# A change to a kernel

A Trainium2 kernel in Tile for eight cores. Each change is traced through the code before it is run; then its result is given, and at the end why.

## The inputs

From the reference program:

~~~python
D_MODEL = 2048
BATCH = 1
SEQ = 256
DEPTH = 1
N_ATTN_HEADS = 8
HEAD_DIM = 128
D_ATTN = N_ATTN_HEADS * HEAD_DIM
D_CONV = D_MODEL - D_ATTN
D_MIX = D_ATTN + D_CONV
D_IN = 3 * D_ATTN + 2 * D_CONV
DILATED_BRANCHES = ((128, 1), (512, 4), (2048, 16))
BLK = 128
CONV_WIDTH = 31
D_FF = ((-(-8 * D_MODEL // 3) + 255) // 256) * 256
D_PLE = 256
EPS = 1e-6
kernel_name = "hymba_dilated_attn_conformer_conv_hybrid"
_drawn_inputs = setup_float32
def setup_float32(seed: int = 0) -> dict:
    key = jax.random.key(0)
    ks = jax.random.split(key, 20)
    def nrm(k, shape, scale):
        return jax.random.normal(k, shape, jnp.float32) * scale
    def gain(k, n):
        return 1.0 + 0.02 * jax.random.normal(k, (DEPTH, n), jnp.float32)
    return {
        "x": nrm(ks[0], (BATCH, SEQ, D_MODEL), 1.0),
        "p": nrm(ks[1], (DEPTH, BATCH, SEQ, D_PLE), 1.0),
        "g_mix": gain(ks[2], D_MODEL),
        "w_in": nrm(ks[3], (DEPTH, D_MODEL, D_IN), D_MODEL ** -0.5),
        "w_dw": nrm(ks[4], (DEPTH, CONV_WIDTH, 1, D_CONV), CONV_WIDTH ** -0.5),
        "b_dw": nrm(ks[5], (DEPTH, D_CONV), 0.02),
        "g_conv_ln": gain(ks[6], D_CONV),
        "b_conv_ln": nrm(ks[7], (DEPTH, D_CONV), 0.02),
        "w_out": nrm(ks[8], (DEPTH, D_MIX, D_MODEL), D_MIX ** -0.5),
        "g_ffn": gain(ks[9], D_MODEL),
        "w_gate": nrm(ks[10], (DEPTH, D_MODEL, D_FF), D_MODEL ** -0.5),
        "w_up": nrm(ks[11], (DEPTH, D_MODEL, D_FF), D_MODEL ** -0.5),
        "w_down": nrm(ks[12], (DEPTH, D_FF, D_MODEL), D_FF ** -0.5),
        "g_ple": gain(ks[13], D_MODEL),
        "w_pgate": nrm(ks[14], (DEPTH, D_MODEL, D_MODEL), D_MODEL ** -0.5),
        "b_pgate": nrm(ks[15], (DEPTH, D_MODEL), 0.02),
        "w_ple": nrm(ks[16], (DEPTH, D_PLE, D_MODEL), D_PLE ** -0.5),
        "g_final": 1.0 + 0.02 * jax.random.normal(ks[17], (D_MODEL,), jnp.float32),
    }
def setup_float32(seed=0):
    import zlib
    import numpy as np
    out = dict(_drawn_inputs(seed))
    spreads = {}
    factors = {'g_mix': 5.547,
     'b_dw': 10.19,
     'g_conv_ln': 18.975,
     'b_conv_ln': 19.963,
     'g_ffn': 4.358,
     'g_ple': 64.0,
     'b_pgate': 64.0,
     'g_final': 8.0}
    for name, (base, spread) in spreads.items():
        noise = np.random.default_rng([zlib.crc32(name.encode()), seed]).standard_normal(out[name].shape)
        drawn = base * np.exp(spread * noise) if base else spread * noise
        out[name] = __import__('jax').numpy.asarray(drawn.astype(out[name].dtype))
    for name, factor in factors.items():
        out[name] = (out[name] * factor).astype(out[name].dtype)
    return out
def setup_inputs():
    return {k: jnp.asarray(v).astype(jnp.bfloat16) for k, v in setup_float32(0).items()}
~~~

## The kernel

This version passes the check below. Lines that stand in the diff are not repeated here, as marked.

~~~python
import numpy as np
import concourse.bass as bass
from concourse import mybir
AX = ("core_a", "core_b", "hbm")
BF = mybir.dt.bfloat16
F32 = mybir.dt.float32
ALU = mybir.AluOpType
# ... lines 8 to 13 stand in the diff
    return {
        "w_dw": (None, None, None, AX),
        "b_dw": (None, AX),
        "g_conv_ln": (None, AX),
        "b_conv_ln": (None, AX),
        "w_out": (None, None, AX),
        "g_ffn": (None, AX),
        "w_gate": (None, None, AX),
        "w_up": (None, None, AX),
        "w_down": (None, AX, None),
        "g_ple": (None, AX),
        "w_pgate": (None, None, AX),
        "b_pgate": (None, AX),
        "w_ple": (None, None, AX),
        "g_final": (AX,),
    }
def _mask_bias():
    q = np.arange(128)[:, None]
    def logcnt(dist):
        ok = dist >= 0
        cnt = (
            (ok & (dist <= 128)).astype(np.float64)
            + (ok & (dist % 4 == 0))
            + (ok & (dist % 16 == 0))
        )
        return np.where(cnt > 0, np.log(np.maximum(cnt, 1.0)), -1e30)
    diag = logcnt(q - np.arange(128)[None, :])
    prev = logcnt(q + 128 - np.arange(128)[None, :])
    return np.concatenate([prev, diag], axis=1).astype(np.float32)
def kernel(tc, ins, outs):
    nc = tc.nc
    E = mybir.EngineType
    mask_dram = nc.inline_tensor(_mask_bias(), name="attn_mask_bias")
    with (
        tc.sbuf_pool(name="sb", bufs=1) as sb,
        tc.psum_pool(name="ps", bufs=1) as ps,
    ):
        _body(tc, nc, ins, outs, sb, ps, mask_dram, E)
def _body(tc, nc, ins, outs, sb, ps, mask_dram, E):
    out = outs[0][0]
    def T(name, shape, dt=BF, **kw):
        return sb.tile(shape, dt, name=name, **kw)
    cnt = [0]
    def bank(n, shape, dt=F32):
        cnt[0] += 1
        return ps.tile(shape, dt, name=f"ps{cnt[0]}", tag=f"b{n}")
    dep_sync = lambda: mybir.DependencyInfo(
        mybir.DependencyClass.Sync, mybir.DependencyReason.DATA
    )
    def after(inst, *befores):
        for b in befores:
# ... lines 65 to 71 stand in the diff
    r_s1 = [T(f"r_s1{h}", [128, 8], F32) for h in range(2)]
    r_dn = [[T(f"r_dn{h}{ct}", [128, 8, 128]) for ct in range(2)] for h in range(2)]
    r_h2 = [[T(f"r_h2{h}{ct}", [128, 8, 128]) for ct in range(2)] for h in range(2)]
    r_s2 = [T(f"r_s2{h}", [128, 8], F32) for h in range(2)]
    r_h3 = [T(f"r_h3{h}", [128, 8, 256]) for h in range(2)]
    r_s3 = [T(f"r_s3{h}", [128, 8], F32) for h in range(2)]
    shared = [*r_st, *r_at, *r_cv, *r_h1, *r_s1, *r_dn[0], *r_dn[1], *r_h2[0], *r_h2[1], *r_s2, *r_h3, *r_s3]
    with (
        tc.manual_schedule(),
        tc.collective(
            replica_groups=GROUPS,
            shared_outs=[t[:] for t in shared],
            sems=len(shared),
        ) as cc,
    ):
        sem_of = {id(t): s for t, s in zip(shared, cc.sems)}
        def send(dst, src):
            d = dst[:]
            if len(d.shape) == 4:
                d = d.rearrange("p r a b -> p r (a b)")
            elif len(d.shape) == 2:
                d = d.unsqueeze(2)
            s = src
            if len(s.shape) == 3:
                s = s.rearrange("p a b -> p (a b)")
            inc = cc.remote_dma_broadcast_einops(
                d, s, remote_sem=sem_of[id(dst)], repeat="R p f -> S p R f"
            )
            cc.wait_inc(sem_of[id(dst)], inc, acquire=[dst[:]])
            return cc.last_trigger
        def exchange(dst, src):
            inc = cc.remote_dma_broadcast_einops(
                dst[:], src, remote_sem=sem_of[id(dst)], rearrange="R P S F -> S P R F"
            )
            cc.wait_inc(sem_of[id(dst)], inc, acquire=[dst[:]])
            return cc.last_trigger
        xs = T("xs", [128, 2, D], tag="s4")
        xv = ins["x"][0].rearrange("(h p) d -> p h d", p=128)
# ... lines 110 to 137 stand in the diff
        win = T("win", [128, 16, 640], tag="sw")
        wv = ins["w_in"][0].rearrange("(c p) n -> p c n", p=128)
        def load_win(j):
            for kh in range(2):
                nc.sync.dma_start(
                    out=win[:, kh * 8 : kh * 8 + 8, j * 128 : (j + 1) * 128],
                    in_=wv[:, kh * 8 : kh * 8 + 8, bass.ds(pid * 128 + 1024 * j, 128)],
                )
        mask = T("mask", [128, 256], F32, tag="t6")
        pp = T("pp", [128, 2, 256], tag="g1")
        wple = T("wple", [128, 2, 256], tag="g2")
        xr = T("xr", [128, 2, 256])
        wo = T("wo", [128, 16, 256], tag="s7")
        wov = ins["w_out"][0].rearrange("(c p) n -> p c n", p=128)
        load_win(3)
        load_win(4)
        load_win(0)
# ... lines 155 to 165 stand in the diff
        nc.tensor.transpose(ptg[:], vt0[:], idb[0:16, 0:16])
        nc.vector.tensor_copy(gm[:], ptg[:])
        wdw = vec[:, 0:31]
        bdw, glnv, blnv = vec[:, 31:32], vec[:, 32:33], vec[:, 33:34]
        gffn, gple = vec[:, 34:36], vec[:, 36:38]
        ss = T("ss", [128, 2], F32)
        junk = T("junk", [128, D], tag="s3")
        xT = T("xT", [128, 16, 256], tag="s5")
        tmp0 = T("tmp0", [128, 2], F32)
        rx = T("rx", [128, 2], F32)
        rrow = T("rrow", [128, 256], F32, tag="t7")
        dg = T("dg", [128, 256], F32, tag="t3")
# ... lines 178 to 192 stand in the diff
                    nc.tensor.transpose(pt[:, c, :], xs[:, h, (q * 8 + c) * 128 : (q * 8 + c + 1) * 128], idb[:])
                nc.vector.tensor_tensor(
                    out=xT[:, q * 8 : q * 8 + 8, h * 128 : (h + 1) * 128],
                    in0=pt[:],
# ... lines 197 to 223 stand in the diff
        def conv(h):
            pc = bank(h, [128, 128])
            for k in range(W):
                nc.tensor.matmul(pc[:], lhsT=diag[:, k, :], rhs=up[:, h * 128 + k : h * 128 + k + 128], start=k == 0, stop=k == W - 1)
# ... lines 228 to 292 stand in the diff
        def zv_mm(kh):
            for h in range(2):
                for c in range(kh * 8, kh * 8 + 8):
                    nc.tensor.matmul(
# ... lines 297 to 342 stand in the diff
        s1 = [T(f"s1{h}", [128, 1], F32) for h in range(2)]
        def out_conv(h):
            po = [bank((6, 7, 2, 3)[2 * h + ct], [128, 128]) for ct in range(2)]
            for ct in range(2):
                nc.tensor.matmul(po[ct][:], lhsT=xr[:, h, ct * 128 : (ct + 1) * 128], rhs=idb[:], start=True, stop=False)
                for r in range(8):
                    nc.tensor.matmul(po[ct][:], lhsT=wo[:, 8 + r, ct * 128 : (ct + 1) * 128], rhs=r_cv[h][:, r, :], start=False, stop=False)
            return po
        def out_attn(h, po):
            for ct in range(2):
# ... lines 353 to 365 stand in the diff
        tr_h1 = [send(r_h1[0], h1g[0][:])]
        tok_stats(0, 4, sq1[0], s1[0], r_s1[0])
        out_attn(1, poB)
        tr_h1.append(send(r_h1[1], h1g[1][:]))
        tok_stats(1, 5, sq1[1], s1[1], r_s1[1])
        for h, po in enumerate((poA, poB)):
            for ct in range(2):
                nc.scalar.copy(out=h1f[h][:, ct, :], in_=po[ct][:])
        pTp = bank(6, [128, 4, 128], BF)
        for kc in range(2):
            for h in range(2):
                nc.tensor.transpose(pTp[:, kc * 2 + h, :], pp[:, h, kc * 128 : (kc + 1) * 128], idb[:])
        ppT = T("ppT", [128, 4, 128], tag="g3")
        nc.scalar.copy(out=ppT[:], in_=pTp[:])
        ple5 = T("ple5", [128, 2, 256], F32)
        ppl = bank(7, [128, 2, 256])
        for h in range(2):
            for kc in range(2):
                nc.tensor.matmul(ppl[:, h, :], lhsT=ppT[:, kc * 2 + h, :], rhs=wple[:, kc, :], start=kc == 0, stop=kc == 1)
        nc.scalar.activation(out=ple5[:], in_=ppl[:], func=ACT.Copy, scale=0.5)
        wgu_ = [T(f"wgu{i}", [128, 2, 1472], tag=f"s{i}") for i in range(8)]
        wgu = lambda k, a, b: wgu_[k // 2][:, k % 2, a:b]
        wgv = ins["w_gate"][0].rearrange("(c p) n -> p c n", p=128)
        wuv = ins["w_up"][0].rearrange("(c p) n -> p c n", p=128)
        for kp in range(8):
# ... lines 391 to 398 stand in the diff
                    after(d, tr_h1[1])
        dwn = T("dwn", [128, 6, D], tag="sw")
# ... lines 401 to 406 stand in the diff
        r1row = [T(f"r1row{h}", [128, 128], F32) for h in range(2)]
# ... lines 408 to 414 stand in the diff
                return [
                    (t * 2 + i, lambda k, t=t, i=i: wgu(k, t * 768 + (2 * g + i) * 128, t * 768 + (2 * g + i + 1) * 128))
                    for t in range(2)
                    for i in range(2)
                ]
            return [
                (0, lambda k: wgu(k, 512, 640)),
                (1, lambda k: wgu(k, 768 + 512, 768 + 640)),
                (2, lambda k: wgu(k, 640, 768)),
            ]
        def gu_mm(h, ks, banks=(0, 1, 2)):
            for g in banks:
                for k in ks:
                    for n, (slot, w) in enumerate(acc_list(g)):
                        nc.tensor.matmul(
                            gub[h][g][:, slot, :], lhsT=w(k), rhs=r_h1[h][:, k // 2, k % 2, :],
                            start=k == 0 and n == 0, stop=k == 15, skip_group_check=True,
                        )
        act = [[None] * 4, [None] * 4]
        def gu_evac(h, g):
            b = gub[h][g]
            n = 2 if g < 2 else 1
            row = r1row[h][:].unsqueeze(1).to_broadcast([128, n, 128])
            gs = T(f"gs{h}{g}", [128, n, 128], F32, tag=f"g{2 * h + g}" if g < 2 else f"gs2{h}")
            us, tt, aa = (T(f"{nm}{h}{g}", [128, n, 128]) for nm in ("us", "tt", "aa"))
            ac = T(f"ac{h}{g}", [128, n, 128])
            nc.vector.tensor_tensor(out=gs[:], in0=b[:, 0:n, :], in1=row, op=ALU.mult)
            nc.scalar.activation(out=tt[:], in_=gs[:], func=ACT.Tanh, scale=0.5)
            nc.vector.tensor_tensor(out=us[:], in0=b[:, n : 2 * n, :], in1=row, op=ALU.mult)
            nc.vector.scalar_tensor_tensor(out=aa[:], in0=tt[:], scalar=1.0, in1=gs[:], op0=ALU.add, op1=ALU.mult)
            nc.vector.scalar_tensor_tensor(out=ac[:], in0=aa[:], scalar=0.5, in1=us[:], op0=ALU.mult, op1=ALU.mult)
# ... lines 446 to 457 stand in the diff
            row_bcast(pr1[:], [r1[h][:, 0:1]], dg1[h])
            nc.scalar.copy(out=r1row[h][:], in_=pr1[:])
        for h in range(2):
            tok_rstd(h, r_s1[h], r1t[h], r1[h])
        for kp in range(8):
            nc.gpsimd.tensor_copy(wgu_[kp][:, :, 704:768], wgu_[kp][:, :, 1408:1472])
        gu_mm(0, range(0, 4))
        gu_row(0)
        gu_mm(1, range(0, 2))
        gu_row(1)
        gu_mm(0, range(4, 6))
        gu_mm(1, range(2, 4))
        gu_mm(0, range(6, 8))
        gu_mm(1, range(4, 6))
        gu_mm(0, range(8, 10))
        gu_mm(1, range(6, 8))
        gu_mm(0, range(10, 16))
        for g in range(3):
            gu_evac(0, g)
        for g in range(3):
            gu_mm(1, range(8, 16), banks=(g,))
            gu_evac(1, g)
        wpg = [T(f"wpg{i}", [128, 8, 256], tag=f"s{i}") for i in range(2)]
        wpv = ins["w_pgate"][0].rearrange("(c p) n -> p c n", p=128)
        for kh in range(2):
            nc.sync.dma_start(out=wpg[kh][:], in_=wpv[:, kh * 8 : kh * 8 + 8, :])
        bpg = T("bpg", [128, 256])
        gfin = T("gfin", [128, 256])
        nc.sync.dma_start(out=bpg[:], in_=ins["b_pgate"][0:1, :].to_broadcast([128, 256]))
        nc.sync.dma_start(out=gfin[:], in_=ins["g_final"][:].unsqueeze(0).to_broadcast([128, 256]))
        h2f = [T(f"h2f{h}", [128, 2, 128], F32) for h in range(2)]
        h2g = [T(f"h2g{h}", [128, 2, 128]) for h in range(2)]
        sq2 = [T(f"sq2{h}", [128, 2, 128]) for h in range(2)]
        s2 = [T(f"s2{h}", [128, 1], F32) for h in range(2)]
        r2 = [T(f"r2{h}", [128, 1], F32) for h in range(2)]
        r2t = [T(f"r2t{h}", [128, 2], F32) for h in range(2)]
        dnS = [[T(f"dnS{h}{ct}", [128, 8, 128]) for ct in range(2)] for h in range(2)]
        def down(h, ct):
            for rh in range(2):
                pd = bank(((6, 7, 0, 1), (3, 4, 5, 6))[h][2 * ct + rh], [128, 4, 128])
# ... lines 498 to 507 stand in the diff
                    nc.vector.tensor_copy(dst, pd[:])
                else:
                    nc.scalar.copy(out=dst, in_=pd[:])
            exchange(r_dn[h][ct], dnS[h][ct][:])
        def combine(h):
            pc = bank(2 if h == 0 else 7, [128, 2, 128])
            for ct in range(2):
                for r in range(8):
# ... lines 516 to 522 stand in the diff
        ee = [T(f"ee{h}", [128, 256], F32, tag=f"t{2 + h}") for h in range(2)]
# ... lines 524 to 529 stand in the diff
        oo = [T(f"oo{h}", [128, 8, 256], tag=f"s{2 + h}") for h in range(2)]
        def pgate(h):
            ht = bank(2 + h, [128, 2, 128])
            for ct in range(2):
                nc.tensor.transpose(ht[:, ct, :], h2f[h][:, ct, :], idf[:])
            pg = bank(0 + h, [128, 256])
            for k in range(16):
                nc.tensor.matmul(pg[:], lhsT=r_h2[h][k // 8][:, k % 8, :], rhs=wpg[k % 8 // 4][:, (k * 2) % 8 + k // 8, :], start=k == 0, stop=k == 15)
            tok_rstd(h, r_s2[h], r2t[h], r2[h])
            nc.vector.scalar_tensor_tensor(out=lg[h][:], in0=pg[:], scalar=r2[h][:, 0:1], in1=bpg[:], op0=ALU.mult, op1=ALU.add)
# ... lines 540 to 549 stand in the diff
            nc.vector.tensor_scalar(out=oo[h][:, 0:5, :], in0=r_h3[h][:, 0:5, :], scalar1=r3[h][:, 0:1], scalar2=None, op0=ALU.mult)
            nc.scalar.activation(out=oo[h][:, 5:8, :], in_=r_h3[h][:, 5:8, :], func=ACT.Copy, scale=r3[h][:, 0:1])
            nc.sync.dma_start(out=ov[:, 0:5, :], in_=oo[h][:, 0:5, :])
            nc.scalar.dma_start(out=ov[:, 5:8, :], in_=oo[h][:, 5:8, :])
        down(0, 0)
        down(0, 1)
        down(1, 0)
        combine(0)
        tok_stats(0, 2, sq2[0], s2[0], r_s2[0])
        down(1, 1)
        pgate(0)
        combine(1)
        tok_stats(1, 4, sq2[1], s2[1], r_s2[1])
        pgate(1)
        final(0)
        final(1)
~~~

## The check

Each version is built for the chip and then run in the instruction-level simulator with its race detector on. The run must end, and the outputs must be finite and agree with the reference within bounds. A version can fail by a data race, a semaphore race, a deadlock, NaN or inf, wrong values, a read of memory that it has not written, or a refusal by the build. The simulator fills memory that was never written with NaN and refuses most reads of bytes that still belong to an earlier tile. Tile gives a tile its slot at its first write; tiles of one tag take their slots in the order in which the code first writes them, while other ready work may be reordered; a deadlock over slots is found when the kernel is built.

## Change 1, to the kernel above

~~~diff
--- before.py
+++ after.py
@@ -8,6 +8,7 @@
 ACT = mybir.ActivationFunctionType
 D = 2048
 EPS = 1e-6
+RD = float(D) ** -0.5
 W = 31
 GROUPS = [list(range(8))]
 def input_shard_spec():
@@ -65,7 +66,7 @@
             if b is not None:
                 tc.add_manual_dep(inst.ins, b.ins.name, dep_sync(), reason="order")
         return inst
-    r_st = [T(f"r_st{h}", [128, 8, 2], F32) for h in range(2)]
+    r_st = [T(f"r_st{h}", [128, 8, 3], F32) for h in range(2)]
     r_at = [T(f"r_at{h}", [128, 8, 128]) for h in range(2)]
     r_cv = [T(f"r_cv{h}", [128, 8, 128]) for h in range(2)]
     r_h1 = [T(f"r_h1{h}", [128, 8, 2, 128]) for h in range(2)]
@@ -110,28 +111,37 @@
         vt0 = T("vt0", [16, 128])
         vt = T("vt", [38, 128])
         nc.scalar.dma_start(out=vt0[:], in_=ins["g_mix"][0].rearrange("(c p) -> c p", p=128))
+        warm = T("warm", [128, 2], F32)
+        nc.vector.memset(warm[:, 0:1], 0.0)
+        nc.scalar.activation(out=warm[:, 1:2], in_=warm[:, 0:1], func=ACT.Tanh)
         for h in range(2):
             nc.sync.dma_start(out=xs[:, h, :], in_=xv[:, h, :])
-        nc.scalar.dma_start(out=vt[0:31, :], in_=ins["w_dw"][0, :, 0, :])
-        nc.scalar.dma_start(out=vt[31:32, :], in_=ins["b_dw"][:, :])
-        nc.scalar.dma_start(out=vt[32:33, :], in_=ins["g_conv_ln"][:, :])
-        nc.scalar.dma_start(out=vt[33:34, :], in_=ins["b_conv_ln"][:, :])
-        nc.scalar.dma_start(out=vt[34:36, :], in_=ins["g_ffn"][0].rearrange("(c p) -> c p", p=128))
-        nc.scalar.dma_start(out=vt[36:38, :], in_=ins["g_ple"][0].rearrange("(c p) -> c p", p=128))
         idb = T("idb", [128, 128])
         idf = T("idf", [128, 128], F32)
         onesf = T("onesf", [128, 128], F32)
         onesb = T("onesb", [128, 1])
+        cst = T("cst", [128, 2], F32)
         mhalf = T("mhalf", [128, 2], F32)
+        eps8 = T("eps8", [128, 3], F32)
         nc.gpsimd.memset(idb[:], 0.0)
         nc.gpsimd.affine_select(
             out=idb[:], in_=idb[:], compare_op=ALU.not_equal, fill=1.0, base=0,
             pattern=[[-1, 128]], channel_multiplier=1,
         )
+        nc.gpsimd.dma_start(out=vt[0:31, :], in_=ins["w_dw"][0, :, 0, :])
+        nc.gpsimd.dma_start(out=vt[31:32, :], in_=ins["b_dw"][:, :])
+        nc.gpsimd.dma_start(out=vt[32:33, :], in_=ins["g_conv_ln"][:, :])
+        nc.gpsimd.dma_start(out=vt[33:34, :], in_=ins["b_conv_ln"][:, :])
+        nc.gpsimd.dma_start(out=vt[34:36, :], in_=ins["g_ffn"][0].rearrange("(c p) -> c p", p=128))
+        nc.gpsimd.dma_start(out=vt[36:38, :], in_=ins["g_ple"][0].rearrange("(c p) -> c p", p=128))
         nc.vector.tensor_copy(idf[:], idb[:])
         nc.vector.memset(onesf[:], 1.0)
         nc.vector.memset(onesb[:], 1.0)
         nc.vector.memset(mhalf[:], -0.5)
+        nc.vector.memset(eps8[:, 0:2], 0.0)
+        nc.vector.memset(eps8[:, 2:3], EPS / 8)
+        nc.vector.memset(cst[:, 0:1], 1.0 / 1024)
+        nc.vector.memset(cst[:, 1:2], -1.0 / 1024)
         up = T("up", [128, 30 + 256])
         nc.gpsimd.memset(up[:, 0:30], 0.0)
         pid = nc.sync.partition_id()
@@ -155,11 +165,6 @@
         load_win(1)
         load_win(2)
         nc.sync.dma_start(out=mask[:], in_=mask_dram[:, :])
-        nc.sync.dma_start(out=xr[:], in_=xv[:, :, bass.ds(pid * 256, 256)])
-        for kh in (1, 0):
-            nc.sync.dma_start(out=wo[:, kh * 8 : kh * 8 + 8, :], in_=wov[:, kh * 8 : kh * 8 + 8, :])
-        nc.sync.dma_start(out=pp[:], in_=ins["p"][0, 0].rearrange("(h p) d -> p h d", p=128))
-        nc.sync.dma_start(out=wple[:], in_=ins["w_ple"][0].rearrange("(c p) n -> p c n", p=128))
         gm = T("gm", [128, 16], F32)
         vec = T("vec", [128, 38], F32)
         ptg = bank(4, [128, 16], BF)
@@ -178,15 +183,14 @@
         hw = T("hw", [128, W], F32)
         diag = T("diag", [128, W, 128], tag="s6")
         hg = T("hg", [128, 2], F32)
-        def rstd_from(dst, ssum, n, tmp):
-            nc.vector.tensor_scalar(out=tmp, in0=ssum, scalar1=1.0 / n, scalar2=EPS, op0=ALU.mult, op1=ALU.add)
-            nc.gpsimd.tensor_tensor(out=dst, in0=tmp, in1=mhalf[:, 0 : dst.shape[1]], op=ALU.pow)
+        def rstd_from(dst, ms):
+            nc.gpsimd.tensor_tensor(out=dst, in0=ms, in1=mhalf[:, 0 : dst.shape[1]], op=ALU.pow)
         def row_bcast(ps_ap, cols, dgt):
             for j, c in enumerate(cols):
                 nc.vector.tensor_scalar(out=dgt[:, j * 128 : (j + 1) * 128], in0=idf[:], scalar1=c, scalar2=None, op0=ALU.mult)
             nc.tensor.matmul(ps_ap, lhsT=onesf[:], rhs=dgt[:, 0 : 128 * len(cols)], start=True, stop=True)
         for h in range(2):
-            nc.scalar.activation(out=junk[:], in_=xs[:, h, :], func=ACT.Square, accum_out=ss[:, h : h + 1])
+            nc.scalar.activation(out=junk[:], in_=xs[:, h, :], func=ACT.Square, scale=RD, accum_out=ss[:, h : h + 1])
             for q in range(2):
                 pt = bank(h * 2 + q, [128, 8, 128], BF)
                 for c in range(8):
@@ -197,27 +201,23 @@
                     in1=gm[:, q * 8 : q * 8 + 8].unsqueeze(2).to_broadcast([128, 8, 128]),
                     op=ALU.mult,
                 )
-        ptv = bank(4, [128, 38], BF)
-        nc.tensor.transpose(ptv[:], vt[:], idb[0:38, 0:38])
-        nc.vector.tensor_copy(vec[:], ptv[:])
-        nc.vector.tensor_scalar(out=hw[:], in0=wdw, scalar1=0.5, scalar2=None, op0=ALU.mult)
-        nc.vector.tensor_scalar(out=hg[:], in0=vec[:, 32:34], scalar1=0.5, scalar2=None, op0=ALU.mult)
-        rstd_from(rx[:], ss[:], D, tmp0[:])
-        pr = bank(5, [128, 256])
-        row_bcast(pr[:], [rx[:, 0:1], rx[:, 1:2]], dg)
-        nc.scalar.copy(out=rrow[:], in_=pr[:])
-        for k in range(W):
-            if k % 2:
-                nc.vector.tensor_scalar(out=diag[:, k, :], in0=idb[:], scalar1=hw[:, k : k + 1], scalar2=None, op0=ALU.mult)
-            else:
-                nc.scalar.activation(out=diag[:, k, :], in_=idb[:], func=ACT.Copy, scale=hw[:, k : k + 1])
+            if h == 0:
+                ptv = bank(4, [128, 38], BF)
+                nc.tensor.transpose(ptv[:], vt[:], idb[0:38, 0:38])
+                nc.vector.tensor_copy(vec[:], ptv[:])
+                nc.vector.tensor_scalar(out=hw[:], in0=wdw, scalar1=0.5, scalar2=None, op0=ALU.mult)
+                nc.vector.tensor_scalar(out=hg[:], in0=vec[:, 32:34], scalar1=0.5, scalar2=None, op0=ALU.mult)
+        nc.vector.tensor_scalar(out=tmp0[:], in0=ss[:], scalar1=EPS, scalar2=None, op0=ALU.add)
+        rstd_from(rx[:], tmp0[:])
+        for j in range(2):
+            nc.vector.tensor_scalar(out=dg[:, j * 128 : (j + 1) * 128], in0=idf[:], scalar1=rx[:, j : j + 1], scalar2=None, op0=ALU.mult)
         def z_mm(z, j, ks=range(16)):
             for c in ks:
                 nc.tensor.matmul(z[:], lhsT=win[:, c, j * 128 : (j + 1) * 128], rhs=xT[:, c, :], start=c == 0, stop=c == 15)
         uc = [T(f"uc{h}", [128, 2, 128], F32) for h in range(2)]
-        st = [T(f"st{h}", [128, 2], F32) for h in range(2)]
-        tots = [T(f"tots{h}", [128, 2], F32) for h in range(2)]
-        lns = [T(f"lns{h}", [128, 6], F32) for h in range(2)]
+        st = [T(f"st{h}", [128, 3], F32) for h in range(2)]
+        tots = [T(f"tots{h}", [128, 3], F32) for h in range(2)]
+        lns = [T(f"lns{h}", [128, 2], F32) for h in range(2)]
         dgl = [T(f"dgl{h}", [128, 256], F32, tag=f"t{4 + h}") for h in range(2)]
         yc = [T(f"yc{h}", [128, 3, 128], F32) for h in range(2)]
         co = [T(f"co{h}", [128, 128]) for h in range(2)]
@@ -228,65 +228,91 @@
             nc.vector.tensor_scalar(out=uc[h][:, 0, :], in0=pc[:], scalar1=bdw, scalar2=None, op0=ALU.add)
             nc.scalar.activation(out=uc[h][:, 1, :], in_=pc[:], func=ACT.Square, bias=bdw)
         def conv_stats(h):
-            pst = bank(4 + h, [128, 2])
-            for j in range(2):
-                nc.tensor.matmul(pst[:, j : j + 1], lhsT=uc[h][:, j, :], rhs=onesf[:, 0:1], start=True, stop=True)
-            nc.vector.tensor_copy(st[h][:], pst[:])
-            send(r_st[h], st[h][:])
-        def conv_ln(h):
+            pst = bank(4 + h, [128, 3])
+            nc.tensor.matmul(pst[:, 0:2], lhsT=uc[h][:, 0, :], rhs=cst[:], start=True, stop=True)
+            nc.tensor.matmul(pst[:, 2:3], lhsT=uc[h][:, 1, :], rhs=cst[:, 0:1], start=True, stop=True)
+            nc.vector.tensor_tensor(out=st[h][:], in0=pst[:], in1=eps8[:], op=ALU.add)
+            return send(r_st[h], st[h][:])
+        def ln_a(h):
+            t, L = tots[h], lns[h]
             nc.vector.tensor_reduce(
-                out=tots[h][:], in_=r_st[h][:].rearrange("p r f -> p f r"), axis=mybir.AxisListType.X, op=ALU.add
-            )
-            L = lns[h]
-            nc.vector.tensor_scalar(out=L[:, 0:2], in0=tots[h][:], scalar1=1.0 / 1024, scalar2=None, op0=ALU.mult)
-            nc.vector.tensor_tensor(out=L[:, 2:3], in0=L[:, 0:1], in1=L[:, 0:1], op=ALU.mult)
+                out=t[:], in_=r_st[h][:].rearrange("p r f -> p f r"), axis=mybir.AxisListType.X, op=ALU.add
+            )
             nc.vector.scalar_tensor_tensor(
-                out=L[:, 3:4], in0=L[:, 1:2], scalar=EPS, in1=L[:, 2:3], op0=ALU.add, op1=ALU.subtract
-            )
-            nc.gpsimd.tensor_tensor(out=L[:, 4:5], in0=L[:, 3:4], in1=mhalf[:, 0:1], op=ALU.pow)
-            nc.vector.tensor_tensor(out=L[:, 5:6], in0=L[:, 0:1], in1=L[:, 4:5], op=ALU.mult)
-            pl = bank(0 + h, [128, 256])
-            row_bcast(pl[:], [L[:, 4:5], L[:, 5:6]], dgl[h])
+                out=L[:, 0:1], in0=t[:, 0:1], scalar=t[:, 1:2], in1=t[:, 2:3], op0=ALU.mult, op1=ALU.add
+            )
+            rstd_from(L[:, 1:2], L[:, 0:1])
+            plm = bank(0 + h, [128, 128])
+            row_bcast(plm[:], [t[:, 0:1]], dgl[h])
+            return plm
+        def ln_b(h, plm):
+            y, d2 = yc[h], dgl[h][:, 128:256]
+            nc.vector.tensor_tensor(out=y[:, 0, :], in0=uc[h][:, 0, :], in1=plm[:], op=ALU.subtract)
+            nc.vector.tensor_scalar(out=d2, in0=idf[:], scalar1=lns[h][:, 1:2], scalar2=None, op0=ALU.mult)
+            plr = bank(4 + h, [128, 128])
+            nc.tensor.matmul(plr[:], lhsT=onesf[:], rhs=d2, start=True, stop=True)
+            return plr
+        def ln_c(h, plr):
             y = yc[h]
-            nc.vector.tensor_tensor(out=y[:, 0, :], in0=uc[h][:, 0, :], in1=pl[:, 0:128], op=ALU.mult)
-            nc.vector.tensor_tensor(out=y[:, 1, :], in0=y[:, 0, :], in1=pl[:, 128:256], op=ALU.subtract)
+            nc.vector.tensor_tensor(out=y[:, 1, :], in0=y[:, 0, :], in1=plr[:], op=ALU.mult)
+            nc.scalar.activation(out=y[:, 2, :], in_=y[:, 1, :], func=ACT.Tanh, scale=hg[:, 0:1], bias=hg[:, 1:2])
             nc.vector.tensor_scalar(
                 out=y[:, 0, :], in0=y[:, 1, :], scalar1=hg[:, 0:1], scalar2=hg[:, 1:2], op0=ALU.mult, op1=ALU.add
             )
-            nc.scalar.activation(out=y[:, 2, :], in_=y[:, 0, :], func=ACT.Tanh)
             nc.vector.scalar_tensor_tensor(
                 out=co[h][:], in0=y[:, 2, :], scalar=1.0, in1=y[:, 0, :], op0=ALU.add, op1=ALU.mult
             )
             return send(r_cv[h], co[h][:])
+        def load_out_weights():
+            after(nc.sync.dma_start(out=xr[:], in_=xv[:, :, bass.ds(pid * 256, 256)]), tr_st[0])
+            for kh in (1, 0):
+                d = nc.sync.dma_start(out=wo[:, kh * 8 : kh * 8 + 8, :], in_=wov[:, kh * 8 : kh * 8 + 8, :])
+                if kh == 0:
+                    after(d, tr_st[1])
+            after(nc.sync.dma_start(out=pp[:], in_=ins["p"][0, 0].rearrange("(h p) d -> p h d", p=128)), tr_cv[0])
+            nc.sync.dma_start(out=wple[:], in_=ins["w_ple"][0].rearrange("(c p) n -> p c n", p=128))
         zcv = bank(6, [128, 256])
         z_mm(zcv, 3)
+        pr = bank(5, [128, 256])
+        nc.tensor.matmul(pr[:], lhsT=onesf[:], rhs=dg[:], start=True, stop=True)
+        zcg = bank(7, [128, 256])
+        z_mm(zcg, 4)
+        for k in range(W):
+            if k == 14:
+                nc.scalar.copy(out=rrow[:], in_=pr[:])
+            if k % 2:
+                nc.vector.tensor_scalar(out=diag[:, k, :], in0=idb[:], scalar1=hw[:, k : k + 1], scalar2=None, op0=ALU.mult)
+            else:
+                nc.scalar.activation(out=diag[:, k, :], in_=idb[:], func=ACT.Copy, scale=hw[:, k : k + 1])
         cvs = T("cvs", [128, 256], F32, tag="t1")
         nc.vector.tensor_tensor(out=cvs[:], in0=zcv[:], in1=rrow[:], op=ALU.mult)
-        zcg = bank(7, [128, 256])
-        z_mm(zcg, 4)
         cgs = T("cgs", [128, 256], F32, tag="t0")
         tg = T("tg", [128, 256], F32, tag="t2")
         for h in range(2):
             sl = slice(h * 128, (h + 1) * 128)
             nc.vector.tensor_tensor(out=cgs[:, sl], in0=zcg[:, sl], in1=rrow[:, sl], op=ALU.mult)
             nc.scalar.activation(out=tg[:, sl], in_=cgs[:, sl], func=ACT.Tanh, scale=0.5)
+        for h in range(2):
+            sl = slice(h * 128, (h + 1) * 128)
             nc.vector.scalar_tensor_tensor(
                 out=up[:, 30 + h * 128 : 30 + (h + 1) * 128], in0=tg[:, sl], scalar=1.0, in1=cvs[:, sl],
                 op0=ALU.add, op1=ALU.mult,
             )
-        conv(0)
         qT = T("qT", [128, 256])
         kT = T("kT", [128, 256])
         zq = bank(2, [128, 256])
         z_mm(zq, 0, range(0, 8))
-        conv_stats(0)
+        conv(0)
         z_mm(zq, 0, range(8, 16))
+        tr_st = [conv_stats(0)]
         nc.vector.scalar_tensor_tensor(out=qT[:], in0=zq[:], scalar=128.0**-0.5, in1=rrow[:], op0=ALU.mult, op1=ALU.mult)
         conv(1)
         zk = bank(3, [128, 256])
         z_mm(zk, 1, range(0, 8))
-        conv_stats(1)
+        tr_st.append(conv_stats(1))
+        plm0 = ln_a(0)
         z_mm(zk, 1, range(8, 16))
+        plr0 = ln_b(0, plm0)
         nc.vector.tensor_tensor(out=kT[:], in0=zk[:], in1=rrow[:], op=ALU.mult)
         vv = T("vv", [128, 2, 128])
         zv = [bank(6, [128, 128]), bank(7, [128, 128])]
@@ -297,46 +323,55 @@
                         zv[h][:], lhsT=xT[:, c, h * 128 : (h + 1) * 128], rhs=win[:, c, 256:384],
                         start=c == 0, stop=c == 15,
                     )
-        zv_mm(0)
+        tr_cv = [ln_c(0, plr0)]
         sA = bank(2, [128, 128])
         sB = bank(3, [128, 256])
+        zv_mm(0)
         nc.tensor.matmul(sA[:], lhsT=qT[:, 0:128], rhs=kT[:, 0:128], start=True, stop=True)
         nc.tensor.matmul(sB[:], lhsT=qT[:, 128:256], rhs=kT[:, :], start=True, stop=True)
-        conv_ln(0)
-        zv_mm(1)
         sm = [T("smA", [128, 128], F32, tag="g4"), T("smB", [128, 256], F32, tag="g0")]
         pe_ = [T("peA", [128, 128]), T("peB", [128, 256])]
         pn = [T("pnA", [128, 128]), T("pnB", [128, 256])]
         mx, nmx, den, rden = (T(n, [128, 2], F32) for n in ("mx", "nmx", "den", "rden"))
-        for h, s_ in enumerate((sA, sB)):
+        def softmax_a(h):
             mk = mask[:, 128:256] if h == 0 else mask[:, :]
             nc.vector.tensor_tensor_reduce(
-                out=sm[h][:], in0=s_[:], in1=mk, scale=1.0, scalar=-3.0e38,
+                out=sm[h][:], in0=(sA, sB)[h][:], in1=mk, scale=1.0, scalar=-3.0e38,
                 op0=ALU.add, op1=ALU.max, accum_out=mx[:, h : h + 1],
             )
             nc.vector.tensor_scalar(out=nmx[:, h : h + 1], in0=mx[:, h : h + 1], scalar1=-1.0, scalar2=None, op0=ALU.mult)
             nc.scalar.activation(
                 out=pe_[h][:], in_=sm[h][:], func=ACT.Exp, bias=nmx[:, h : h + 1], accum_out=den[:, h : h + 1]
             )
+        def softmax_b(h):
             nc.vector.reciprocal(rden[:, h : h + 1], den[:, h : h + 1])
             nc.vector.tensor_scalar(out=pn[h][:], in0=pe_[h][:], scalar1=rden[:, h : h + 1], scalar2=None, op0=ALU.mult)
+        softmax_a(0)
+        softmax_a(1)
+        plm1 = ln_a(1)
+        zv_mm(1)
+        softmax_b(0)
+        plr1 = ln_b(1, plm1)
+        softmax_b(1)
+        tr_cv.append(ln_c(1, plr1))
         for h in range(2):
             nc.scalar.activation(out=vv[:, h, :], in_=zv[h][:], func=ACT.Copy, scale=rx[:, h : h + 1])
-        conv_ln(1)
         pTs = T("pTs", [128, 3, 128])
         pT = bank(5, [128, 3, 128], BF)
+        oT = bank(4, [128, 2, 128])
+        ao = T("ao", [128, 2, 128])
         nc.tensor.transpose(pT[:, 0, :], pn[0][:], idb[:])
+        nc.vector.tensor_copy(pTs[:, 0, :], pT[:, 0, :])
         nc.tensor.transpose(pT[:, 1, :], pn[1][:, 0:128], idb[:])
         nc.tensor.transpose(pT[:, 2, :], pn[1][:, 128:256], idb[:])
-        nc.vector.tensor_copy(pTs[:], pT[:])
-        oT = bank(4, [128, 2, 128])
+        nc.vector.tensor_copy(pTs[:, 1:3, :], pT[:, 1:3, :])
         nc.tensor.matmul(oT[:, 0, :], lhsT=vv[:, 0, :], rhs=pTs[:, 0, :], start=True, stop=True)
+        nc.scalar.copy(out=ao[:, 0, :], in_=oT[:, 0, :])
+        tr_at = [send(r_at[0], ao[:, 0, :])]
         nc.tensor.matmul(oT[:, 1, :], lhsT=vv[:, 0, :], rhs=pTs[:, 1, :], start=True, stop=False)
         nc.tensor.matmul(oT[:, 1, :], lhsT=vv[:, 1, :], rhs=pTs[:, 2, :], start=False, stop=True)
-        ao = T("ao", [128, 2, 128])
-        nc.scalar.copy(out=ao[:], in_=oT[:])
-        for h in range(2):
-            tr_at = send(r_at[h], ao[:, h, :])
+        nc.scalar.copy(out=ao[:, 1, :], in_=oT[:, 1, :])
+        tr_at.append(send(r_at[1], ao[:, 1, :]))
         h1f = [T(f"h1f{h}", [128, 2, 128], F32) for h in range(2)]
         h1g = [T(f"h1g{h}", [128, 2, 128]) for h in range(2)]
         sq1 = [T(f"sq1{h}", [128, 2, 128]) for h in range(2)]
@@ -353,13 +388,14 @@
                 for r in range(8):
                     nc.tensor.matmul(po[ct][:], lhsT=wo[:, r, ct * 128 : (ct + 1) * 128], rhs=r_at[h][:, r, :], start=False, stop=r == 7)
                 nc.vector.tensor_scalar(out=h1g[h][:, ct, :], in0=po[ct][:], scalar1=gffn[:, ct : ct + 1], scalar2=None, op0=ALU.mult)
-                nc.scalar.activation(out=sq1[h][:, ct, :], in_=po[ct][:], func=ACT.Square)
+                nc.scalar.activation(out=sq1[h][:, ct, :], in_=po[ct][:], func=ACT.Square, scale=RD)
         def tok_stats(h, b, sq, s, rdst):
             pst = bank(b, [128, 1])
             for ct in range(2):
                 nc.tensor.matmul(pst[:], lhsT=sq[:, ct, :], rhs=onesb[:], start=ct == 0, stop=ct == 1)
-            nc.vector.tensor_copy(s[:], pst[:])
+            nc.vector.tensor_scalar(out=s[:], in0=pst[:], scalar1=EPS / 8, scalar2=None, op0=ALU.add)
             return send(rdst, s[:])
+        load_out_weights()
         poA = out_conv(0)
         poB = out_conv(1)
         out_attn(0, poA)
@@ -391,8 +427,10 @@
             ks = slice(2 * kp, 2 * kp + 2)
             for view, o in ((wgv, 0), (wuv, 768)):
                 d = nc.sync.dma_start(out=wgu_[kp][:, :, o : o + 704], in_=view[:, ks, :])
+                if kp == 0 and o == 0:
+                    after(d, tr_cv[0])
                 if kp == 1 and o == 0:
-                    after(d, tr_at)
+                    after(d, tr_cv[1], tr_at[0], tr_at[1])
                 if kp == 3 and o == 0:
                     after(d, tr_h1[0])
                 if kp == 4 and o == 0:
@@ -401,6 +439,7 @@
         wdv = ins["w_down"][0]
         for c in range(5):
             nc.sync.dma_start(out=dwn[:, c, :], in_=wdv[c * 128 : (c + 1) * 128, :])
+        nc.gpsimd.memset(dwn[64:128, 5, :], 0.0)
         nc.sync.dma_start(out=dwn[0:64, 5, :], in_=wdv[640:704, :])
         r1 = [T(f"r1{h}", [128, 1], F32) for h in range(2)]
         r1t = [T(f"r1t{h}", [128, 2], F32) for h in range(2)]
@@ -408,7 +447,7 @@
         dg1 = [T(f"dg1{h}", [128, 128], F32) for h in range(2)]
         def tok_rstd(h, rsrc, rt, rd):
             nc.vector.tensor_reduce(out=rt[:, 0:1], in_=rsrc[:], axis=mybir.AxisListType.X, op=ALU.add)
-            rstd_from(rd[:], rt[:, 0:1], D, rt[:, 1:2])
+            rstd_from(rd[:], rt[:, 0:1])
         gub = [[bank(g, [128, 4, 128]) for g in range(3)], [bank(3 + g, [128, 4, 128]) for g in range(3)]]
         def acc_list(g):
             if g < 2:
@@ -446,12 +485,13 @@
             act[h][g] = ac
             if g == 2:
                 gs5, us5, tt5, aa5 = (T(f"{nm}{h}5", [64, 128], dt) for nm, dt in (("gs", F32), ("us", BF), ("tt", BF), ("aa", BF)))
-                ac5 = T(f"ac{h}5", [64, 128])
+                ac5 = T(f"ac{h}5", [128, 128])
+                nc.gpsimd.memset(ac5[64:128, :], 0.0)
                 nc.vector.tensor_tensor(out=gs5[:], in0=b[0:64, 2, :], in1=r1row[h][0:64, :], op=ALU.mult)
                 nc.scalar.activation(out=tt5[:], in_=gs5[:], func=ACT.Tanh, scale=0.5)
                 nc.vector.tensor_tensor(out=us5[:], in0=b[64:128, 2, :], in1=r1row[h][64:128, :], op=ALU.mult)
                 nc.vector.scalar_tensor_tensor(out=aa5[:], in0=tt5[:], scalar=1.0, in1=gs5[:], op0=ALU.add, op1=ALU.mult)
-                nc.vector.scalar_tensor_tensor(out=ac5[:], in0=aa5[:], scalar=0.5, in1=us5[:], op0=ALU.mult, op1=ALU.mult)
+                nc.vector.scalar_tensor_tensor(out=ac5[0:64, :], in0=aa5[:], scalar=0.5, in1=us5[:], op0=ALU.mult, op1=ALU.mult)
                 act[h][3] = ac5
         def gu_row(h):
             pr1 = bank(6 + h, [128, 128])
@@ -498,10 +538,9 @@
                 for i in range(4):
                     col = ((rh * 4 + i) * 2 + ct) * 128
                     for c in range(6):
-                        kp = 128 if c < 5 else 64
                         rhs = act[h][c // 2][:, c % 2, :] if c < 4 else act[h][2][:, 0, :] if c == 4 else act[h][3][:]
                         nc.tensor.matmul(
-                            pd[:, i, :], lhsT=dwn[0:kp, c, col : col + 128], rhs=rhs, start=c == 0, stop=c == 5
+                            pd[:, i, :], lhsT=dwn[:, c, col : col + 128], rhs=rhs, start=c == 0, stop=c == 5
                         )
                 dst = dnS[h][ct][:, rh * 4 : rh * 4 + 4, :]
                 if rh == 0:
@@ -516,7 +555,7 @@
                     nc.tensor.matmul(pc[:, ct, :], lhsT=idb[:], rhs=r_dn[h][ct][:, r, :], start=r == 0, stop=r == 7)
                 nc.vector.tensor_tensor(out=h2f[h][:, ct, :], in0=pc[:, ct, :], in1=h1f[h][:, ct, :], op=ALU.add)
                 nc.vector.tensor_scalar(out=h2g[h][:, ct, :], in0=h2f[h][:, ct, :], scalar1=gple[:, ct : ct + 1], scalar2=None, op0=ALU.mult)
-                nc.scalar.activation(out=sq2[h][:, ct, :], in_=h2f[h][:, ct, :], func=ACT.Square)
+                nc.scalar.activation(out=sq2[h][:, ct, :], in_=h2f[h][:, ct, :], func=ACT.Square, scale=RD)
                 send(r_h2[h][ct], h2g[h][:, ct, :])
         lg = [T(f"lg{h}", [128, 256], F32, tag=f"t{h}") for h in range(2)]
         th_ = [T(f"th{h}", [128, 256], F32, tag=f"t{4 + h}") for h in range(2)]
@@ -524,6 +563,7 @@
         h3 = [T(f"h3{h}", [128, 256], F32, tag=f"t{6 + h}") for h in range(2)]
         h3g = [T(f"h3g{h}", [128, 256]) for h in range(2)]
         s3 = [T(f"s3{h}", [128, 1], F32) for h in range(2)]
+        s3e = [T(f"s3e{h}", [128, 1], F32) for h in range(2)]
         r3 = [T(f"r3{h}", [128, 1], F32) for h in range(2)]
         r3t = [T(f"r3t{h}", [128, 2], F32) for h in range(2)]
         jk = T("jk", [128, 256])
@@ -540,10 +580,11 @@
             nc.scalar.activation(out=th_[h][:], in_=lg[h][:], func=ACT.Tanh, scale=0.5)
             nc.vector.scalar_tensor_tensor(out=ee[h][:], in0=th_[h][:], scalar=1.0, in1=ple5[:, h, :], op0=ALU.add, op1=ALU.mult)
             nc.vector.tensor_tensor(out=h3[h][:], in0=ee[h][:], in1=ht[:].rearrange("p a b -> p (a b)"), op=ALU.add)
-            nc.scalar.activation(out=jk[:], in_=h3[h][:], func=ACT.Square, accum_out=s3[h][:])
+            nc.scalar.activation(out=jk[:], in_=h3[h][:], func=ACT.Square, scale=RD, accum_out=s3[h][:])
             nc.vector.tensor_tensor(out=h3g[h][:], in0=h3[h][:], in1=gfin[:], op=ALU.mult)
             send(r_h3[h], h3g[h][:])
-            send(r_s3[h], s3[h][:])
+            nc.vector.tensor_scalar(out=s3e[h][:], in0=s3[h][:], scalar1=EPS / 8, scalar2=None, op0=ALU.add)
+            send(r_s3[h], s3e[h][:])
         def final(h):
             tok_rstd(h, r_s3[h], r3t[h], r3[h])
             ov = out[h * 128 : (h + 1) * 128, :].rearrange("p (r f) -> p r f", r=8)
~~~

### Trace

1. Hunks in order.
- `RD` is added, equal to 2048^-0.5; `r_st` grows to `[128, 8, 3]`.
- `warm`, `cst` and `eps8` are new; six `vt` loads move from the scalar queue to gpsimd.
- Loads of `xr`, `wo`, `pp` and `wple` move into `load_out_weights`.
- `rstd_from` loses its scaling; Squares gain `scale=RD`.
- The `vt` transpose (bank 4) moves into trip h=0; the `dg` matmul (bank 5), the `rrow` copy and the diagonals move among the z matmuls.
- The conv layer norm becomes `ln_a`, `ln_b`, `ln_c` on banks 0/1 and 4/5; `lns` shrinks; softmax is split.
- `pTs` and `ao` are evacuated in parts; `tr_at` becomes a list, beside new `tr_st` and `tr_cv`.
- `tok_stats` adds EPS/8; the weight loads get new `after` edges.
- `dwn[64:128, 5, :]` and `ac5[64:128, :]` are zeroed, and the down matmul uses K=128 throughout.
- `sq2` and `s3` are scaled; `s3e` is new.

2. Constants. `D = 2048` precedes `RD`. `warm[:, 0:1]` is set by vector before the Tanh reads it; column 1 has no reader. `eps8` is covered by memsets over 0:2 and 2:3, `cst` by 0:1 and 1:2. All are fp32 in SBUF. Growth is a few small padded tiles, so no space sum is needed.

3. The `vt` loads. Does gpsimd make an illegal DMA? Both sides are bf16, with no transpose and no PSUM. The Trainium skill's DMA page lists plain copies from GpSimd as SWDGE, so the engine is allowed. Rows 0:31, 31, 32, 33, 34:36 and 36:38 cover all 38 before `transpose(ptv[:], vt[:], ...)`. Tile supplies the completion waits. `idb` is finished by `affine_select` and read afterwards.

4. The h=0 placement. Bank 4 holds `ptg`, whose reader `tensor_copy(gm[:], ptg[:])` comes earlier in the program. `ptv` then takes bank 4 and is read into `vec`; `hw` and `hg` follow. The aliases `wdw`, `bdw` and `gffn` are views of `vec`, and their readers come later. Trip h=1 uses banks 2 and 3. No cycle arises: the transpose's wait on `vt` needs only gpsimd work that needs neither `xT` nor `vec`.

5. Input norm. `accum_out` gives sum((x·RD)²), which is the mean square; `tmp0` adds EPS; `rstd_from(rx[:], tmp0[:])` raises to -0.5 with `mhalf[:, 0:2]`. Both columns of `dg` are written before `matmul(pr[:], lhsT=onesf[:], rhs=dg[:])`. `rrow` is copied at k == 14, before `cvs` reads it. Bank 5 then goes to `pst` for h=1, after that copy. The even trips 0, 2, …, 30 write `diag` on scalar and the odd ones on vector, so all 31 slots are filled before `conv(0)`.

6. Conv statistics. `matmul(pst[:, 0:2], ... rhs=cst[:])` gives sum(u)/1024 and its negative; the other matmul gives sum(u²)/1024. Does the second `start=True` damage the first group? The Trainium skill's PSUM page says the flag clears written bits over the bank and leaves data alone. The first group is already complete, so columns 0:2 stay. The add reads one PSUM tensor and one SBUF tensor, within the VectorE limit.
Summed over eight cores, t holds m, -m and E[u²]+EPS, since 8·(EPS/8) = EPS. `(t0 * t1) + t2` is E[u²] - m² + EPS, the right variance.

7. The exchange with three columns. `st[h][:]` is `[128, 3]` and `r_st[h][:]` is `[128, 8, 3]`; in `repeat="R p f -> S p R f"`, f is 3 on both sides. The other statistics use f=1, so nothing printed ties f to an even number. `sem_of` is keyed by tile and each `r_st[h]` is sent once, so no semaphore receives a second increment.

8. Layer norm pieces. `plm` takes bank h after `pc`'s two readers, the `uc` writes. `row_bcast` puts m on the diagonal in `dgl[:, 0:128]`, and the ones matmul spreads m along rows. `ln_b` uses `dgl[:, 128:256]` for rstd and bank 4+h, after `pst` was read by the `st` add. `ln_c` forms (u-m)·rstd. Tanh computes `func(scale * in + bias)` from `y[:, 1, :]`, matching `hg` applied in the `tensor_scalar`. `y[:, 0, :]` is overwritten only after the multiply has read it, and Tile orders that. Both halves give the old formula.

9. Do the interleavings break an open accumulation? zq is open in bank 2 while `conv(0)` runs in bank 0. zk is open in bank 3 during `conv_stats(1)` (bank 5) and `plm0` (bank 0). zv[0] and zv[1] are open in 6 and 7 while sA, sB and plm1 use 2, 3 and 1. No `start` falls in a bank with another open group in that quadrant.

10. Bank order afterwards. Bank 4 runs pst0, plr0, oT; bank 5 runs pst1, plr1, pT. `oT` is declared before its first write, but `ln_c(0, plr0)` already precedes it. `pT` follows `ln_c(1, plr1)`. Bank 6 goes from zcv (read by `cvs`) to zv[0] (read by `vv`) to `poA`. No tile waits for a reader that comes later.

11. Can the split evacuation collide? PE writes `pT[:, 1, :]` after vector is asked to copy `pT[:, 0, :]` in the same bank. These are accesses to one tile, and Tile's bank tracker serializes two engines on a bank. The same applies to `oT` against the scalar copies. `oT[:, 1, :]` has `start=True`, which leaves the data of column block 0 alone.

12. Delayed loads. `load_out_weights()` is called after both `tr_st`, both `tr_cv` and all attention sends exist, so its indices are valid. Could an edge form a cycle? Its DMAs wait for triggers placed earlier; those sends depend on conv and norm work, which needs none of `xr`, `wo`, `pp`, `wple`. `out_conv` comes after and is the first reader of `xr` and `wo`. Tag g1 is written by `pp` before `gs01`, g2 by `wple` before `gs10`, s7 by `wo` before `wgu7`, so tag order holds. The `after` calls at kp 0 and 1 pass instruction handles, never lists, so the `b.ins.name` access is good.

13. K=128 in `down`. Chunk 5 now reads `dwn[64:128, 5, :]` and `ac5[64:128, :]`. `nc.gpsimd.memset(dwn[64:128, 5, :], 0.0)` and the DMA to `dwn[0:64, 5, :]` cover every row. `nc.gpsimd.memset(ac5[64:128, :], 0.0)` and the vector write to `ac5[0:64, :]` cover the other operand. The extra products are 0·0, neither stale nor NaN. The slot from `win` frees after the `zv_mm` reads, which are earlier. GpSimd touches only SBUF here.

14. Remaining norms. `s` is the per-core partial mean square plus EPS/8; `tok_rstd` sums eight and takes the power. `rt[:, 1:2]` now has neither writer nor reader. `s3e` is written from `s3` before `send(r_s3[h], s3e[h][:])`. The three sources `sq1`, `sq2` and `s3` all carry RD, and all three callers of `rstd_from` pass two arguments. None is left unscaled or scaled twice.

15. Weighing. No fault was found. The riskiest new access is the read of the padded rows by the K=128 matmul; the `dwn` and `ac5` memsets close it. Next come the reordered banks 4 and 5, closed by the order `ln_c` before `pT` and `oT`. The internals of the three-column remote send stay unseen, a small residual risk. The forecast is that the version passes.

Verdict before the run: it passes the check (chance of passing: 89 in 100).

### Result

The version passed the check.

## Why change 1 passed

A near version was refused by the build:

~~~text
AssertionError: tensor_scalar on nc.gpsimd: op0=add and op1=pow must each be one of bypass, add, subtract, mult, max, min, is_equal, is_gt, is_ge, is_le, is_lt, the Pool engine's TENSOR_SCALAR op set (neuron-cc: NCC_IXCG966 "Instruction engine check failed (Pool)"; a bit-vector op pair is a Vector-engine-only form there, NCC_IBIR766). not_equal and the bit-vector ops run on nc.vector.tensor_scalar; divide, pow, mod and abs_max on neither engine's tensor_scalar
~~~

From that version to this one:

~~~diff
--- before.py
+++ after.py
@@ -122,4 +122,6 @@
         onesb = T("onesb", [128, 1])
         cst = T("cst", [128, 2], F32)
+        mhalf = T("mhalf", [128, 2], F32)
+        eps8 = T("eps8", [128, 3], F32)
         nc.gpsimd.memset(idb[:], 0.0)
         nc.gpsimd.affine_select(
@@ -136,4 +138,7 @@
         nc.vector.memset(onesf[:], 1.0)
         nc.vector.memset(onesb[:], 1.0)
+        nc.vector.memset(mhalf[:], -0.5)
+        nc.vector.memset(eps8[:, 0:2], 0.0)
+        nc.vector.memset(eps8[:, 2:3], EPS / 8)
         nc.vector.memset(cst[:, 0:1], 1.0 / 1024)
         nc.vector.memset(cst[:, 1:2], -1.0 / 1024)
@@ -180,5 +185,5 @@
         hg = T("hg", [128, 2], F32)
         def rstd_from(dst, ms):
-            nc.gpsimd.tensor_scalar(out=dst, in0=ms, scalar1=EPS, scalar2=-0.5, op0=ALU.add, op1=ALU.pow)
+            nc.gpsimd.tensor_tensor(out=dst, in0=ms, in1=mhalf[:, 0 : dst.shape[1]], op=ALU.pow)
         def row_bcast(ps_ap, cols, dgt):
             for j, c in enumerate(cols):
@@ -203,5 +208,6 @@
                 nc.vector.tensor_scalar(out=hw[:], in0=wdw, scalar1=0.5, scalar2=None, op0=ALU.mult)
                 nc.vector.tensor_scalar(out=hg[:], in0=vec[:, 32:34], scalar1=0.5, scalar2=None, op0=ALU.mult)
-        rstd_from(rx[:], ss[:])
+        nc.vector.tensor_scalar(out=tmp0[:], in0=ss[:], scalar1=EPS, scalar2=None, op0=ALU.add)
+        rstd_from(rx[:], tmp0[:])
         for j in range(2):
             nc.vector.tensor_scalar(out=dg[:, j * 128 : (j + 1) * 128], in0=idf[:], scalar1=rx[:, j : j + 1], scalar2=None, op0=ALU.mult)
@@ -226,5 +232,5 @@
             nc.tensor.matmul(pst[:, 0:2], lhsT=uc[h][:, 0, :], rhs=cst[:], start=True, stop=True)
             nc.tensor.matmul(pst[:, 2:3], lhsT=uc[h][:, 1, :], rhs=cst[:, 0:1], start=True, stop=True)
-            nc.vector.tensor_copy(st[h][:], pst[:])
+            nc.vector.tensor_tensor(out=st[h][:], in0=pst[:], in1=eps8[:], op=ALU.add)
             return send(r_st[h], st[h][:])
         def ln_a(h):
@@ -388,5 +394,5 @@
             for ct in range(2):
                 nc.tensor.matmul(pst[:], lhsT=sq[:, ct, :], rhs=onesb[:], start=ct == 0, stop=ct == 1)
-            nc.vector.tensor_copy(s[:], pst[:])
+            nc.vector.tensor_scalar(out=s[:], in0=pst[:], scalar1=EPS / 8, scalar2=None, op0=ALU.add)
             return send(rdst, s[:])
         load_out_weights()
@@ -558,4 +564,5 @@
         h3g = [T(f"h3g{h}", [128, 256]) for h in range(2)]
         s3 = [T(f"s3{h}", [128, 1], F32) for h in range(2)]
+        s3e = [T(f"s3e{h}", [128, 1], F32) for h in range(2)]
         r3 = [T(f"r3{h}", [128, 1], F32) for h in range(2)]
         r3t = [T(f"r3t{h}", [128, 2], F32) for h in range(2)]
@@ -577,5 +584,6 @@
             nc.vector.tensor_tensor(out=h3g[h][:], in0=h3[h][:], in1=gfin[:], op=ALU.mult)
             send(r_h3[h], h3g[h][:])
-            send(r_s3[h], s3[h][:])
+            nc.vector.tensor_scalar(out=s3e[h][:], in0=s3[h][:], scalar1=EPS / 8, scalar2=None, op0=ALU.add)
+            send(r_s3[h], s3e[h][:])
         def final(h):
             tok_rstd(h, r_s3[h], r3t[h], r3[h])
~~~

The place most easily broken is the power on GpSimd. `rstd_from` lost its scaling line, so EPS had to move elsewhere. The near version folded it into `nc.gpsimd.tensor_scalar(... op0=ALU.add, op1=ALU.pow)`. The build refused that: the message says the Pool `tensor_scalar` takes a fixed set of ops, and that `pow` runs on neither engine's `tensor_scalar`.

The line that keeps this version right is `nc.gpsimd.tensor_tensor(out=dst, in0=ms, in1=mhalf[:, 0 : dst.shape[1]], op=ALU.pow)`. It is another instruction, already used in the passing kernel, with the exponent read from `mhalf`, which `nc.vector.memset(mhalf[:], -0.5)` fills.

EPS must then arrive before the power. `tmp0` adds it once for `rx`. The other sums run over eight cores, so each core adds `EPS / 8`: column 2 of `eps8` in `st`, the add in `tok_stats`, and `s3e`. Eight shares give one EPS. The division by 2048 sits in `scale=RD` before the square, and the conv mean in `cst`.

The K=128 product of the last chunk is also safe: both operands have rows 64:128 zeroed by memsets.

On a chip. No chip run of this version is shown, and a pass in the simulator leaves that open.

The trace in hindsight. The forecast was right. Steps 5, 6 and 14 decided the values by counting EPS and the scale through each norm. Step 5 quotes the power but never tests whether GpSimd accepts `pow` in that form, which is the point the near version's refusal exposes; that legality was left unexamined. Step 10 is true but shown only in part: it concludes "No tile waits for a reader that comes later." from banks 4 to 6, and `out_conv` also takes 7, 2 and 3, which step 10 did not walk. Their printed readers, `vv` for bank 7 and `softmax_a` for 2 and 3, do come earlier, so the claim stands there. Step 7 leaned on unseen send internals; the pass settles the three-column send in the simulator. Its words "no semaphore receives a second increment" are false as written: in a push every sending core adds to the receiver's semaphore, so what one send per tile gives is a single announced total. Step 1 says that Squares gain `scale=RD`, but the Square in `conv` has no scale; its division is in `cst`.

To carry over. When a scale or epsilon is folded out of a norm, check that each remaining op is accepted by that exact instruction on that engine, and that per-core epsilon shares add up to one after the cross-core sum.
